# A change to a kernel

A Trainium2 kernel in raw Bass. Each change is traced through the code before it is run; then its result is given, and at the end why.

## The inputs

From the reference program:

~~~python
D_MODEL = 2048
BATCH = 1
SEQ = 256
DEPTH = 2
DEC_BATCH = 8
DEC_SEQ = 8
PAST_LEN = 2048
PAGE_SIZE = 128
BRANCH = D_MODEL // 2
N_BRANCH = 3
A_HEADS = 16
A_KV_HEADS = 4
A_HEAD_DIM = BRANCH // A_HEADS
A_GROUP = A_HEADS // A_KV_HEADS
WINDOW = 128
ROPE_THETA = 10000.0
POOL_WINDOWS = (2, 4, 8, 16)
POOL_GROUPS = 4
POOL_GROUP_DIM = BRANCH // POOL_GROUPS
POOL_HIST = 15
C_HEADS = 4
C_KEY = BRANCH // 2
C_DK = C_KEY // C_HEADS
C_DV = BRANCH // C_HEADS
C_GATE_RANK = 16
C_GATE_TAU = 16.0
GLA_CHUNK = 64
EPS = 1e-6
SPLITS = (BRANCH, A_KV_HEADS * A_HEAD_DIM, A_KV_HEADS * A_HEAD_DIM, BRANCH,
          BRANCH, BRANCH,
          C_KEY, C_KEY, BRANCH, C_GATE_RANK, BRANCH,
          N_BRANCH * D_MODEL)
IN_COLS = sum(SPLITS)
kernel_name = 'hybrid_swa_pool_gla_gated_step'
_drawn_inputs = setup_inputs
def setup_inputs(seed: int = 0) -> dict:
    key = jax.random.key(seed)
    ks = jax.random.split(key, 20)
    f32 = jnp.float32
    nrm = lambda k, shape: jax.random.normal(k, shape, dtype=f32)
    return {
        'x_prompt': nrm(ks[0], (BATCH, SEQ, D_MODEL)),
        'x_sample': nrm(ks[1], (DEC_BATCH, DEC_SEQ, D_MODEL)),
        'cache_a_k': nrm(ks[2], (DEPTH, DEC_BATCH, WINDOW, A_KV_HEADS, A_HEAD_DIM)),
        'cache_a_v': nrm(ks[3], (DEPTH, DEC_BATCH, WINDOW, A_KV_HEADS, A_HEAD_DIM)),
        'state_pool': nrm(ks[4], (DEPTH, DEC_BATCH, POOL_HIST, BRANCH)),
        'state_gla': nrm(ks[5], (DEPTH, DEC_BATCH, C_HEADS, C_DK, C_DV)),
        'norm_g': 1.0 + 0.02 * nrm(ks[6], (DEPTH, D_MODEL)),
        'w_in': nrm(ks[7], (DEPTH, D_MODEL, IN_COLS)) * D_MODEL ** -0.5,
        'q_norm_g': 1.0 + 0.02 * nrm(ks[8], (DEPTH, A_HEAD_DIM)),
        'k_norm_g': 1.0 + 0.02 * nrm(ks[9], (DEPTH, A_HEAD_DIM)),
        'sinks': nrm(ks[10], (DEPTH, A_HEADS)),
        'w_pool': nrm(ks[11], (DEPTH, POOL_GROUPS, POOL_GROUP_DIM, POOL_GROUP_DIM)) * POOL_GROUP_DIM ** -0.5,
        'pool_scale': 1.0 + 0.02 * nrm(ks[12], (DEPTH, BRANCH)),
        'w_gate_lr': nrm(ks[13], (DEPTH, C_GATE_RANK, C_KEY)) * C_GATE_RANK ** -0.5,
        'b_gate': 0.1 * nrm(ks[14], (DEPTH, C_KEY)),
        'gla_norm_g': 1.0 + 0.02 * nrm(ks[15], (DEPTH, C_DV)),
        'w_branch': nrm(ks[16], (DEPTH, N_BRANCH, BRANCH, D_MODEL)) * BRANCH ** -0.5,
        'w_out': nrm(ks[17], (DEPTH, D_MODEL, D_MODEL)) * D_MODEL ** -0.5,
    }
def setup_inputs(seed=0):
    import zlib
    import numpy as np
    out = dict(_drawn_inputs(seed))
    spreads = {}
    factors = {'q_norm_g': 58.575, 'sinks': 32.271, 'pool_scale': 7.561, 'gla_norm_g': 6.427}
    for name, (base, spread) in spreads.items():
        noise = np.random.default_rng([zlib.crc32(name.encode()), seed]).standard_normal(out[name].shape)
        drawn = base * np.exp(spread * noise) if base else spread * noise
        out[name] = __import__('jax').numpy.asarray(drawn.astype(out[name].dtype))
    for name, factor in factors.items():
        out[name] = (out[name] * factor).astype(out[name].dtype)
    return out
~~~

## The kernel

This version passes the check below. Parts that the changes do not touch are left out, as marked.

~~~python
from contextlib import ExitStack
import concourse.bass as bass
from concourse import mybir
F32 = mybir.dt.float32
F32R = mybir.dt.float32r
BF16 = mybir.dt.bfloat16
U8 = mybir.dt.uint8
ALU = mybir.AluOpType
ACT = mybir.ActivationFunctionType
AX = mybir.AxisListType
P = 128
DEPTH = 2
D = 2048
BRANCH = 1024
SEQ = 256
NB = 8
TS = 8
SMP = NB * TS
TOK = SEQ + SMP
KT_D = D // P
WINDOW = 128
HEADS = 16
KVH = 4
HD = 64
GH = 4
DK = 128
DV = 256
# ... lines 28 to 32 left out
G_CQ, G_CK, G_CV, G_U, G_BZ, G_K, G_V, G_Q, G_CZ, G_AZ = 0, 2, 4, 8, 12, 16, 17, 18, 22, 26
# ... lines 34 to 50 left out
LR_GROUP = LR_AT // 4
C_COS, C_SIN, C_IDENT, C_BLOCK, C_KEEP, C_INVC, C_BSEL, C_END = 0, 320, 640, 768, 896, 1216, 1280, 1288
R_NG, R_QG, R_KG, R_SINK, R_SSINK, R_PS, R_BG, R_GG, R_END = 0, 16, 17, 18, 34, 35, 43, 47, 49
SAMPLE_AT = (53, 55, 57, 59, 61, 63, 65, 66)
def half_head(k):
    return divmod(k, GH)
def state_no(k):
    half, h = half_head(k)
    return 2 * h + half
NEAR = 6
POOL_AT = (40, 44, 47, 52)
def near_chunks(k):
    return 3 if k <= 3 else 2
def near_width(k):
    return 16 if k else 32
def side_steps():
    at = {}
    def put(beat, name, k, banks):
        at.setdefault(beat, []).append((name, k, banks))
    put(10, "gate", 0, (0, 1, 2, 3))
    for k in range(8):
        put(19 + 2 * k, "level", k, (k % 2,) if k < NEAR else (0, 1))
    for k in range(4):
        put(22 + 4 * k, "v_turn_prompt", k, (3,))
        put(23 + 4 * k, "v_turn_sample", k, (3,))
    put(38, "k_turn", 0, (0, 1, 2))
    for k in range(4):
        put(POOL_AT[k], "pool", k, (2, 3))
    put(41, "first_chunk", 0, (0, 1, 2, 3))
    put(45, "second_chunk", 0, (0, 1, 2, 3))
    for k in range(8):
        put(SAMPLE_AT[k], "sample_gla", k, (0, 1, 3))
    put(67, "sample_out", 0, (2,))
    for k in range(2):
        put(69 + 2 * k, "gla_norm", k, (0, 1))
    put(72, "k_norm", 0, (2, 3))
    put(75, "kv_turn", 0, (2, 3))
    for k in range(4):
        put(79 + 4 * k, "q_norm", k, (2, 3))
    for j in range(8):
        n, banks = (83 + 4 * j, (0, 1)) if j < 3 else (93 + 2 * (j - 3), ((2, 3), (0, 1))[(j - 3) % 2])
        put(n, "scores", j, banks)
        put(n + 2, "p_turn", j, banks)
        put(n + 3, "pv", j, banks)
    for k in range(4):
        n = 103 + 2 * k
        put(n, "sample_scores", k, (k % 2,))
        put(n + 2, "sample_p_turn", k, (k % 2,))
        put(n + 3, "sample_pv", k, (2,))
    return at
STEPS = side_steps()
ORDER = [(n, k) for b in sorted(STEPS) for n, k, _ in STEPS[b]]
BANKS = {(n, k): banks for b in STEPS for n, k, banks in STEPS[b]}
STEP_NO = {s: i for i, s in enumerate(ORDER)}
N_STEPS = len(ORDER)
SQUARES_AT = {70: ("k_norm", 0)}
SQUARES_AT.update({77 + 4 * k: ("q_norm", k) for k in range(4)})
ROPE_END = {75: ("k_norm", 0), 81: ("q_norm", 0)}
ROPE_END.update({82 + 4 * k: ("q_norm", k) for k in range(1, 4)})
TAKE = {g: first_beat(g) + 3 for g in range(N_IN)}
TAKE.update({g: first_beat(g) + 4 for g in range(G_CZ, G_AZ + 1)})
TAKE.update({27: 115, 28: 118})
RMS_BEAT = 5
TAKE[0] = RMS_BEAT + 1
FIRST = 4
WARM = 20
def squares_at(beat):
    return {2: (0, 1, 2), 3: (3, 4, 5), 4: (6, 7)}.get(beat, ())
def scored_at(beat):
    return any(n in ("scores", "sample_scores") for n, _, _ in STEPS.get(beat, ()))
TAKEN_AT = {b: g for g, b in TAKE.items()}
GATED = [g for g in range(N_IN) if G_BZ <= g < G_K or g >= G_CZ]
def gated_at(beat, stage):
    wait = {G_AZ: 2}
    return [g for g in GATED if TAKE[g] + wait.get(g, 0) + stage == beat and g != GATED[-1]]
STACK_AT = (39, 40, 47, 48)
def state_load(l, k):
    per_layer = len(range(k % STATES, 8, STATES))
    return per_layer * l + k // STATES + 1
def slot_banks(j):
    return BANKS[("scores", j)]
def trunk(nc, ins, outs):
    with ExitStack() as ctx:
        def sem(name):
            return ctx.enter_context(nc.semaphore(name))
        top = [nc.sbuf_base + 64 - nc.sbuf_base % 64]
        def place(name, shape, dt=F32, at=None):
            size = {F32: 4, F32R: 4, BF16: 2, U8: 1}[dt]
            for s in shape[1:]:
                size *= s
            if at is None:
                at = top[0]
                top[0] += -(-size // 64) * 64
            return nc.alloc_sbuf_tensor_at(name, shape, dt, offset=at)
        xg_hi = place("xg_hi", [P, KT_D, TOK], F32R)
        xg_lo = place("xg_lo", [P, KT_D, TOK], F32R)
        mix0 = top[0]
        mg_hi = place("mg_hi", [P, KT_D, TOK], F32R)
        mg_lo = place("mg_lo", [P, KT_D, TOK], F32R)
        br0 = top[0]
        T1 = TOK * 4
        part_b, part_c, part_a = br0, br0 + 16 * T1, br0 + 32 * T1
        top[0] += 48 * T1
        br_hi = [None] * 3
        br_lo = [None] * 3
        for n, at in ((BR_B, part_b), (BR_C, part_c), (BR_A, part_a)):
            br_hi[n] = place(f"branch_hi{n}", [P, 8, TOK], F32R, at=at)
            br_lo[n] = place(f"branch_lo{n}", [P, 8, TOK], F32R, at=at + 8 * T1)
        raw0 = top[0]
        raw = [place(f"raw{i}", [P, 1024]) for i in range(RAWS)]
        w_lo = [place(f"w_lo{i}", [P, 1024], F32R, at=raw0 + 4096 * i) for i in range(RAWS)]
        w_hi = [place(f"w_hi{i}", [P, 1024], F32R) for i in range(HIS)]
        const = place("const", [P, C_END])
# ... lines 164 to 195 left out
        s1 = place("s1", [P, GH, DV], at=mix0 + 24 * T1)
# ... lines 197 to 200 left out
        sums = place("sums", [P, 2, EXT], at=part_b + 3648)
# ... lines 202 to 206 left out
        k_sel = place("k_sel", [P, 4, DK], F32R, at=part_c + 12288 + 6144)
        k_stack = place("k_stack", [P, 2, GH * DK], F32R, at=mix0 + 28 * T1)
        o_tok = place("o_tok", [P, 2, 256], at=top[0])
        v_stack = [place("v_stack0", [P, 1024], F32R), place("v_stack1", [P, 1024], F32R, at=att0)]
# ... lines 211 to 220 left out
        state = place("state", [P, STATES, 4, DV], at=part_a)
# ... lines 222 to 227 left out
        side = ctx.enter_context(nc.psum_tensor("side", [P, 4, 512], F32))
# ... lines 229 to 269 left out
        def wait_mark(e, *key):
            s, v = marks[key]
            e.wait_ge(s, v)
        class Counted:
# ... lines 274 to 282 left out
            def mark(self, *key):
                marks[key] = (self.s, self.value())
# ... lines 285 to 318 left out
        def _(dve):
# ... lines 320 to 341 left out
            def wait_step(l, name, k):
                dve.wait_ge(step_done, N_STEPS * l + STEP_NO[(name, k)] + 1)
# ... lines 344 to 400 left out
            def pool_pair(l, gi, G, end):
# ... lines 402 to 407 left out
                for t in range(2):
# ... lines 409 to 411 left out
                    last = dve.tensor_tensor(out, ps[:, t, SEQ:TOK].rearrange("p (b t) -> p b t", t=TS),
                                             rstd[:, SEQ:TOK].rearrange("p (b t) -> p b t", t=TS), ALU.mult)
                    if t == 0:
                        v(last)
                last.then_inc(main_free, 1)
                settle_group(G)
                marks[("ext_full", l, gi)] = (main_free, G + 1)
                src, step = ext, 1
                for i in range(gi + 1):
                    n = 2 * step - 1
                    dst = (sums, sums2)[i % 2]
                    tt(dst[:, :, n:EXT], src[:, :, n:EXT], src[:, :, n - step:EXT - step], ALU.add)
                    src, step = dst, 2 * step
# ... lines 425 to 439 left out
            def gated_parts(g):
                n, g0, o = ((BR_B, G_BZ, o_ab) if g < G_K else (BR_C, G_CZ, o_c) if g < G_AZ else (BR_A, G_AZ, o_ab))
# ... lines 442 to 447 left out
            def gate_product(l, g):
                n, o, i = gated_parts(g)
                if g == G_AZ:
# ... lines 451 to 487 left out
            def level_prep(l, k):
                B = LEVELS[k - 1]
                e4, n = segs(lev_e, B)
                b4, _ = segs(cb, B)
# ... lines 492 to 496 left out
            def level_scale(l, k):
                B = LEVELS[k - 1]
# ... lines 499 to 502 left out
            def level_take(l, k):
                wait_step(l, "level", k)
                B = LEVELS[k - 1]
# ... lines 506 to 512 left out
            def near_take(l, k):
                wait_step(l, "level", k)
                B = LEVELS[k - 1] if k else 0
                b0, = BANKS[("level", k)]
# ... lines 517 to 567 left out
            def sample_sel(l, k):
# ... lines 569 to 573 left out
                v(dve.tensor_tensor(k_sel[0:96, :, :], src, sel, ALU.mult))
                v.mark("k_sel", l, k)
# ... lines 576 to 587 left out
            def stack_low(l, n):
# ... lines 589 to 594 left out
                else:
                    out = slice(32 * (1 - half), 32 * (1 - half) + 32)
                    v(dve.tensor_tensor(v_stack[half][out, :], v_gla[rows, 2, :],
                                        v_stack[half][rows, :].bitcast(F32), ALU.subtract))
# ... lines 599 to 625 left out
            def rope_end(l, name, k):
# ... lines 627 to 630 left out
                if name == "q_norm":
# ... lines 632 to 638 left out
            def prompt_softmax(l, j):
                p, small = probs[j % 2], smalls[j % 2]
                b0, b1 = slot_banks(j)
                wait_step(l, "scores", j)
# ... lines 643 to 670 left out
            def sample_softmax(l, k):
                p, small = probs[k % 2], smalls[k % 2]
                b0, = BANKS[("sample_scores", k)]
                wait_step(l, "sample_scores", k)
# ... lines 675 to 701 left out
            def vector_probs(l, beat):
                for name, k, _ in STEPS.get(beat, ()):
                    if name == "scores":
                        prompt_probs(l, k)
                    elif name == "sample_scores":
                        sample_probs(l, k)
            def vector_softmax(l, beat):
                for name, k, _ in STEPS.get(beat, ()):
                    if name == "scores":
                        prompt_softmax(l, k)
                    elif name == "sample_scores":
                        sample_softmax(l, k)
            def vector_part(l, beat):
# ... lines 715 to 744 left out
                if beat - 1 in SQUARES_AT:
                    dve.wait_ge(squares_hi, 5 * l + sorted(SQUARES_AT).index(beat - 1) + 1)
# ... lines 747 to 752 left out
                if TAKEN_AT.get(beat, G_CZ) < G_CZ:
# ... lines 754 to 762 left out
                for name, k, _ in STEPS.get(beat, ()):
# ... lines 764 to 780 left out
                    elif name in ("k_norm", "q_norm"):
                        rope_pair(l, name, k)
                if TAKEN_AT.get(beat, 0) >= G_CZ:
# ... lines 784 to 883 left out
        def _(act):
# ... lines 885 to 917 left out
            def wait_step(l, name, k):
                act.wait_ge(step_done, N_STEPS * l + STEP_NO[(name, k)] + 1)
            def vec(*key):
                wait_mark(act, *key)
# ... lines 922 to 944 left out
            def ext_fill(l, gi):
# ... lines 946 to 950 left out
                for t in range(2):
                    a(act.activation(ext[:, t, 0:HIST], hist[:, 2 * gi + t, 0:HIST], ACT.Copy))
                    last = act.activation(
                        ext[:, t, HIST + SEQ:EXT].rearrange("p (b t) -> p b t", t=HIST + TS)[:, :, 0:HIST],
                        hist[:, 2 * gi + t, HIST:].rearrange("p (b t) -> p b t", t=HIST), ACT.Copy)
                    if t == 0:
                        a(last)
                give(last)
# ... lines 959 to 961 left out
                for t in range(2):
                    a(act.activation(hist[:, 2 * gi + t, 0:HIST], ext[:, t, SEQ:SEQ + HIST], ACT.Copy))
                    a(act.activation(
                        hist[:, 2 * gi + t, HIST:].rearrange("p (b t) -> p b t", t=HIST),
                        ext[:, t, HIST + SEQ:EXT].rearrange("p (b t) -> p b t", t=HIST + TS)[:, :, TS:], ACT.Copy))
                a.mark("hist", l, gi)
            def gate_high(l, g):
                n, g0 = (BR_B, G_BZ) if g < G_K else (BR_C, G_CZ) if g < G_AZ else (BR_A, G_AZ)
                i = 2 * (g - g0)
                vec("gated", l, g)
                act.activation(br_hi[n][:, i:i + 2, :], ta[:, :, :], ACT.Copy).then_inc(gated_hi, 1)
            def gate_take(l, g):
                if G_U <= g < G_BZ:
                    hist_take(l, g - G_U)
                if g in GATED:
                    if g < G_CZ:
                        vec("taken", l, g)
                        act.activation(tc[:, :, :], ta[:, :, :], ACT.Sigmoid).then_inc(gate_sigmoid, 1)
                        table[0] = None
                    else:
                        use_table(EXP_TANH_TABLE)
                        vec("taken", l, g)
                        act.activation(tc[:, :, :], ta[:, :, :], ACT.Tanh, scale=0.5).then_inc(gate_sigmoid, 1)
                if g == GATED[-1]:
                    gate_high(l, g)
            def scalar_part(l, beat):
                if l == 0:
                    for j in squares_at(beat):
                        first_squares(j)
                if beat == RMS_BEAT:
                    act.wait_ge(rms_done, l + 1)
                    marks[("rms_taken", l, 0)] = inverse_root(rstd[:, :], rms_psum, 1.0 / D)
                if beat == 35:
                    vec("end_gap", l, 0)
                    give(act.activation(lev_e[:, :, :], lev_e[:, :, :], ACT.Exp))
                if beat in (35, 38, 42, 46):
                    ext_fill(l, {35: 0, 38: 1, 42: 2, 46: 3}[beat])
                if TAKEN_AT.get(beat, G_CZ) < G_CZ:
                    gate_take(l, TAKEN_AT[beat])
                for name, k, banks in STEPS.get(beat, ()):
                    if name == "gate":
                        use_ln_exp()
                        vec("gate_in", l, 0)
                        a(act.activation(lev_e[:, :, :], lev_q[:, :, :], ACT.Abs))
                        a.settle()
                        a(act.activation(lev_e[:, :, :], lev_e[:, :, :], ACT.Exp, scale=-1.0))
                        a.settle()
                        act.activation(lev_e[:, :, :], lev_e[:, :, :], ACT.Ln, bias=1.0).then_inc(softplus_done, 1)
                    elif name == "v_turn_prompt":
                        wait_step(l, name, k)
                        a(act.activation(v_gla[:, 0:2, 256 * k:256 * k + 256],
                                         side[:, 3, :].rearrange("p (c n) -> p c n", c=2), ACT.Copy))
                        a.mark(name, l, k)
                    elif name == "v_turn_sample":
                        wait_step(l, name, k)
                        a(act.activation(v_gla[0:SMP, 2, 256 * k:256 * k + 256], side[0:SMP, 3, 0:256], ACT.Copy))
                        a.mark(name, l, k)
                    elif name == "k_turn":
                        wait_step(l, name, k)
                        for c in range(2):
                            a(act.activation(ko_tok[:, c, :], side[:, c, :], ACT.Copy))
                        a(act.activation(ko_tok[0:SMP, 2, :], side[0:SMP, 2, :], ACT.Copy))
                        a.settle()
                        a.mark(name, l, k)
                    elif name == "first_chunk":
                        wait_step(l, name, k)
                        a(act.activation(s1[:, :, :], side[:, 0:2, :].rearrange("p b (h n) -> p (b h) n", h=2), ACT.Copy))
                        a(act.activation(o_c[:, :, 0:P], side[:, 2:4, :].rearrange("p b (c n) -> p (b c) n", c=4),
                                         ACT.Copy))
                        a.mark(name, l, k)
                    elif name == "second_chunk":
                        wait_step(l, name, k)
                        a(act.activation(o_c[:, :, P:SEQ], side[:, 0:2, :].rearrange("p b (c n) -> p (b c) n", c=4),
                                         ACT.Copy))
                        a.mark(name, l, k)
                    elif name == "sample_gla" and k % GH == GH - 1:
                        half = k // GH
                        wait_step(l, name, k)
                        a(act.activation(o_tok[:, half, :], side[:, 3, 256 * half:256 * half + 256], ACT.Copy))
                        a.mark("sample_tok", l, half)
                    elif name == "sample_out":
                        wait_step(l, name, k)
                        a(act.activation(o_c[:, :, SEQ:TOK], side[:, 2, :].rearrange("p (c n) -> p c n", c=8), ACT.Copy))
                        a.settle()
                        a.mark(name, l, k)
                    elif name == "gla_norm":
                        wait_step(l, name, k)
                        if k:
                            vec("gla_scaled", l, 0)
                        marks[("gla_ms", l, k)] = inverse_root(tb[:, :, :], side[:, 0:2, 0:TOK], 1.0 / DV)
                    elif name in ("k_norm", "q_norm"):
                        wait_step(l, name, k)
                        if name == "k_norm":
                            vec("gla_scaled", l, 1)
                        marks[("head_ms", l, (name, k))] = inverse_root(tb[:, :, :], side[:, 2:4, 0:TOK], 1.0 / HD)
                    elif name == "kv_turn":
                        wait_step(l, name, k)
                        act.wait_ge(s2_out, 16 * l + 16)
                        a(act.activation(v_tok[:, 0:2, :], side[:, 2, :].rearrange("p (c n) -> p c n", c=2), ACT.Copy))
                        a(act.activation(v_tok[0:SMP, 2, :], side[0:SMP, 3, 0:256], ACT.Copy))
                        a.mark(name, l, k)
                    elif name == "scores":
                        p, small = probs[k % 2], smalls[k % 2]
                        use_exp()
                        vec("masked", l, k)
                        for i in range(4):
                            lo, n = ((0, 256), (384, 256), (256, 128), (640, 128))[i]
                            a(act.activation(p[:, lo:lo + n], p[:, lo:lo + n], ACT.Exp, bias=small[:, 4 + i:5 + i],
                                             accum_out=small[:, 12 + i:13 + i]))
                        act.activation(small[:, 20:24], small[:, 8:12], ACT.Exp).then_inc(exps_done, 1)
                    elif name == "p_turn":
                        wait_step(l, name, k)
                        a(act.activation(probs[k % 2][:, :].rearrange("p (h k) -> p h k", h=2),
                                         side[:, banks[0]:banks[0] + 2, 0:384], ACT.Copy))
                        a.mark(name, l, k)
                    elif name == "pv":
                        wait_step(l, name, k)
                        a(act.activation(o_ab[:, k, 0:SEQ].rearrange("p (c t) -> p c t", c=2),
                                         side[:, banks[0]:banks[0] + 2, 384:512], ACT.Copy))
                        a.mark(name, l, k)
                    elif name == "sample_scores":
                        p, small = probs[k % 2], smalls[k % 2]
                        use_exp()
                        vec("sample_masked", l, k)
                        for i in range(2):
                            a(act.activation(p[:, 192 * i:192 * i + 192], p[:, 192 * i:192 * i + 192], ACT.Exp,
                                             bias=small[:, 4 + i:5 + i], accum_out=small[:, 12 + i:13 + i]))
                        act.activation(small[:, 20:22], small[:, 8:10], ACT.Exp).then_inc(exps_done, 1)
                    elif name == "sample_p_turn":
                        wait_step(l, name, k)
                        s3 = side[:, banks[0], :].rearrange("p (b n) -> p b n", b=4)
                        p3 = probs[k % 2][:, 0:512].rearrange("p (b n) -> p b n", b=4)
                        a(act.activation(p3[:, 0:2, :], s3[:, 0:2, :], ACT.Copy))
                        a(act.activation(p3[0:SMP, 2:4, :], s3[0:SMP, 2:4, :], ACT.Copy))
                        a.mark(name, l, k)
                    elif name == "sample_pv" and k == 3:
                        wait_step(l, name, k)
                        give(act.activation(o_ab[:, :, SEQ:TOK], side[:, 2, :].rearrange("p (c n) -> p c n", c=8),
                                            ACT.Copy))
                        marks[(name, l, k)] = (act_given, given[0])
                for g in gated_at(beat, 1):
                    gate_high(l, g)
                if TAKEN_AT.get(beat, 0) >= G_CZ:
                    gate_take(l, TAKEN_AT[beat])
                if beat in STACK_AT:
                    n = STACK_AT.index(beat)
                    half = n % 2
                    rows = slice(32 * half, 32 * half + 32)
                    if n < 2:
                        a(act.activation(k_stack[0:32, half, :], ko_tok[rows, 2, :], ACT.Copy))
                        last = act.activation(k_stack[32:64, half, :], ko_tok[rows, 2, :], ACT.Copy)
                    else:
                        a(act.activation(v_stack[half][rows, :], v_gla[rows, 2, :], ACT.Copy))
                        last = act.activation(v_stack[half][64:96, :], v_gla[rows, 2, :], ACT.Copy)
                    last.then_inc(stack_hi, 1)
                for k in range(1, 8):
                    if beat == 17 + 2 * k:
                        B = LEVELS[k - 1]
# ... lines 1120 to 1169 left out
        def _(sp):
            for Q in range(BEATS * DEPTH):
# ... lines 1172 to 1178 left out
                for name, k, _ in STEPS.get(Q % BEATS - RAWS, ()):
                    if name in ("k_norm", "q_norm"):
# ... lines 1181 to 1193 left out
        def _(pool):
# ... lines 1195 to 1210 left out
            for l in range(DEPTH):
# ... lines 1212 to 1223 left out
                for k in range(1, 8):
                    B = LEVELS[k - 1]
# ... lines 1226 to 1244 left out
                    wait_mark(pool, "sample_state", l, k)
                    load(outs["state_s"][l, state_no(k)], state[:, k % STATES, :, :], state_out[k % STATES])
                    if 1 <= k and k - 1 + STATES < 8:
                        m = k - 1
                        pool.wait_ge(state_out[m % STATES], 16 * state_load(l, m))
                        load(state[:, m % STATES, :, :], ins["state"][l, state_no(m + STATES)], state_in[m % STATES])
                for m in range(8 - STATES, 8):
                    pool.wait_ge(state_out[m % STATES], 16 * state_load(l, m))
                load(cache_k[:, :, :, :], ins["cache_k"][l], caches_in)
                load(cache_v[:, :, :], ins["cache_v"][l], caches_in)
                wait_mark(pool, "roped", l, ("k_norm", 0))
                load(outs["k_new"][l], k_a[:, :, P:TOK], kv_out)
                s, n = marks[("taken", l, G_V)]
                pool.wait_ge(s, n)
                load(outs["v_new"][l], tb[:, :, P:SEQ], kv_out)
                wait_mark(pool, "kv_turn", l, 0)
                load(outs["new_v_s"][l, :, WINDOW - TS:WINDOW, :], v_tok[0:SMP, 2, :], kv_out)
                for j in range(8):
                    slot = (ta, tb)[j % 2]
                    if j < 2:
                        wait_mark(pool, "merged", l, PAIRS)
                    else:
                        pool.wait_ge(y_out[j % 2], 16 * (4 * l + (j - 2) // 2 + 1))
                        if l < DEPTH - 1:
                            wait_mark(pool, "xg", l + 1, j - 2)
                    load(slot[:, :, :], ins["x_pairs"][j] if l == 0 else ins["y_mid"][j], res_in[j % 2])
                    if 1 <= j < PAIRS - 1 or j == PAIRS - 1 and l < DEPTH - 1:
                        store_y(l, j - 1)
                if l < DEPTH - 1:
                    store_y(l, PAIRS - 1)
                    for i in range(2):
                        pool.wait_ge(y_out[i], 64 * (l + 1))
            pool.wait_ge(hist_out, 16 * DEPTH)
            pool.wait_ge(s2_out, 16 * DEPTH)
            pool.wait_ge(kv_out, 48 * DEPTH)
            pool.wait_ge(window_out, 32 * DEPTH)
        @block.tensor
        def _(pe):
            def free_banks(l, step):
                i = STEP_NO[step]
                for b in BANKS[step]:
                    for m in range(i - 1, i - 1 - N_STEPS, -1):
                        s = ORDER[m % N_STEPS]
                        if b in BANKS[s]:
                            ll = l + (m // N_STEPS)
                            if ll >= 0 and s in READ_BY:
                                for key in READ_BY[s]:
                                    wait_mark(pe, key[0], ll, key[1])
                            break
            READ_BY = {("gate", 0): [("gate_in", 0)], ("k_turn", 0): [("k_turn", 0)],
                       ("first_chunk", 0): [("first_chunk", 0)],
                       ("second_chunk", 0): [("second_chunk", 0), ("second_state", 0)],
                       ("kv_turn", 0): [("kv_turn", 0)], ("k_norm", 0): [("head_ms", ("k_norm", 0))]}
            for k in range(8):
                READ_BY[("level", k)] = [("att", k)]
                READ_BY[("sample_gla", k)] = [("sample_state", k)]
                READ_BY[("scores", k)] = [("masked", k)]
                READ_BY[("p_turn", k)] = [("p_turn", k)]
                READ_BY[("pv", k)] = [("pv", k)]
            READ_BY[("sample_gla", GH - 1)].append(("sample_tok", 0))
            READ_BY[("sample_gla", 7)].append(("sample_tok", 1))
            READ_BY[("sample_out", 0)] = [("sample_out", 0)]
            for k in range(4):
                READ_BY[("v_turn_prompt", k)] = [("v_turn_prompt", k)]
                READ_BY[("v_turn_sample", k)] = [("v_turn_sample", k)]
                READ_BY[("pool", k)] = [("pooled", k)]
                READ_BY[("q_norm", k)] = [("head_ms", ("q_norm", k))]
                READ_BY[("sample_scores", k)] = [("sample_masked", k)]
                READ_BY[("sample_p_turn", k)] = [("sample_p_turn", k)]
            READ_BY[("sample_pv", 3)] = [("sample_pv", 3)]
            for k in range(2):
                READ_BY[("gla_norm", k)] = [("gla_ms", k)]
            def mm(out, lhsT, rhs, start=True, stop=True):
                return pe.matmul(out, lhsT, rhs, start=start, stop=stop)
            def turn(out, src):
                return pe.transpose(out, src, ident[0:src.shape[0], 0:src.shape[0]])
            def rank_products(Q, G, k0, first, last):
                out = main[:, 2 * (G % 2), 0:TOK]
                for s in range(2):
                    pe.wait_ge(lo_ready, Q * 2 + (s + 1))
                    for kk in range(4):
                        k, c = k0 + 4 * s + kk, 512 * s + P * kk
                        both = w_hi[Q % HIS][:, c:c + P]
                        mm(out, both, xg_hi[:, k, :], first and s == 0 and kk == 0, False)
                        ins_ = mm(out, both, xg_lo[:, k, :], False, last and s == 1 and kk == 3)
                    ins_.then_inc(half_used, 1)
            def block_products(Q, G, tiles, hi, lo, k0, first, last, opening=None):
                base = 2 * (G % 2)
                for s in range(2):
                    wh, wl = w_hi[Q % HIS], w_lo[Q % RAWS]
                    if opening is not None:
                        wait_mark(pe, "xg", opening, k0 // 2 + s)
                    pe.wait_ge(lo_ready, Q * 2 + (s + 1))
                    pairs = [(kk, t) for kk in range(2) for t in range(tiles)]
                    if Q == BEATS * DEPTH - 1:
                        pairs.sort(key=lambda pair: pair[1])
                    for kk, t in pairs:
                        k = k0 + 2 * s + kk
                        c = 512 * s + kk * 256 + t * P
                        out = main[:, base + t, 0:TOK]
                        st = first and s == 0 and kk == 0
                        sp_ = last and s == 1 and kk == 1
                        mm(out, wh[:, c:c + P], hi[:, k, :], st, False)
                        mm(out, wh[:, c:c + P], lo[:, k, :], False, False)
                        ins_ = mm(out, wl[:, c:c + P], hi[:, k, :], False, sp_)
# ... lines 1350 to 1352 left out
            def side_step(l, name, k, banks):
                free_banks(l, (name, k))
                wm = lambda *key: wait_mark(pe, *key)
                if name == "gate":
# ... lines 1357 to 1359 left out
                    for h in range(GH):
                        rows = slice(2 * RANK * h, 2 * RANK * h + 2 * RANK)
                        last = mm(side[:, h, 0:TOK], w_gate[rows, :], ta[rows, 0, :])
                elif name == "level":
# ... lines 1364 to 1371 left out
                    if k < NEAR:
                        w = near_width(k)
                        for c in range(near_chunks(k)):
                            for h in range(GH):
                                for j in range(4 if c < 2 else 2):
# ... lines 1377 to 1381 left out
                                    last = mm(side[32 * j:32 * j + 32, banks[0], at:at + w], kk[:, h, lo:lo + 32], q)
                    else:
                        for c in range(2):
                            lo = P * c
                            for h in range(GH):
                                q = odd_blocks(qq[:, h:h + 1, :], LEVELS[k - 1], lo, lo + P)
                                last = mm(side[:, c, 64 * h:64 * h + 64], kk[:, h, lo:lo + P],
                                          q.rearrange("p h a b -> p (h a) b"))
                elif name == "v_turn_prompt":
                    wm("taken", l, G_CV + k)
                    for c in range(2):
                        for t in range(2):
                            last = turn(side[:, 3, 256 * c + P * t:256 * c + P * t + P],
                                        o_c[:, 2 * k + t, P * c:P * c + P])
                elif name == "v_turn_sample":
                    for t in range(2):
                        last = turn(side[0:SMP, 3, P * t:P * t + P], o_c[:, 2 * k + t, SEQ:TOK])
                elif name == "k_turn":
                    wm("carry", l, 0)
                    for h in range(GH):
                        for c in range(2):
                            turn(side[:, c, DK * h:DK * h + DK], lev_k[:, h, P * c:P * c + P])
                        last = turn(side[0:SMP, 2, DK * h:DK * h + DK], lev_k[:, h, SEQ:TOK])
                elif name == "pool":
                    wm("diff", l, k)
                    pe.wait_ge(w_pool_in, 16 * l + 16)
                    for t in range(2):
                        for c in range(2):
                            last = mm(side[:, 2 + t, 0:TOK], w_pool[:, 2 * k + c, P * t:P * t + P], diff[:, c, :],
                                      c == 0, c == 1)
                elif name == "first_chunk":
                    wm("k_turn", l, 0)
                    wm("v_turn_sample", l, 3)
                    wm("att", l, 7)
                    for h in range(GH):
                        mm(side[:, h // 2, 256 * (h % 2):256 * (h % 2) + 256], ko_tok[:, 0, DK * h:DK * h + DK],
                           v_gla[:, 0, DV * h:DV * h + DV])
                    for c in range(8):
                        last = mm(side[:, 2 + c // 4, P * (c % 4):P * (c % 4) + P], v_gla[:, 0, P * c:P * c + P],
                                  att_p[:, 0, P * (c // 2):P * (c // 2) + P])
                elif name == "second_chunk":
                    wm("first_chunk", l, 0)
                    for c in range(8):
                        h, out = c // 2, side[:, c // 4, P * (c % 4):P * (c % 4) + P]
                        mm(out, v_gla[:, 1, P * c:P * c + P], att_p[:, 1, P * h:P * h + P], True, False)
                        mm(out, s1[:, h, P * (c % 2):P * (c % 2) + P], lev_q[:, h, P:SEQ], False, True)
                    for h in range(GH):
                        last = mm(side[:, 2 + h // 2, 256 * (h % 2):256 * (h % 2) + 256],
                                  ko_tok[:, 1, DK * h:DK * h + DK], v_gla[:, 1, DV * h:DV * h + DV])
                elif name == "sample_gla":
                    half, h = half_head(k)
                    pe.wait_ge(state_in[k % STATES], 16 * state_load(l, k))
                    wm("k_sel", l, k)
                    if h == 0:
                        wm("queries", l, half)
                    for b in range(4):
                        mm(side[32 * b:32 * b + 32, 3, 256 * half:256 * half + 256],
                           q_pad[:, P * h + 32 * b:P * h + 32 * b + 32], state[:, k % STATES, b, :],
                           h == 0, h == GH - 1)
                    for b in range(4):
                        last = mm(side[:, b // 2, 256 * (b % 2):256 * (b % 2) + 256], k_sel[0:96, b, :],
                                  v_stack[half][0:96, DV * h:DV * h + DV])
                elif name == "sample_out":
                    wm("sample_tok", l, 1)
                    for c in range(8):
                        pe.matmul(side[:, 2, SMP * c:SMP * c + SMP], v_gla[0:SMP, 2, P * c:P * c + P],
                                  att_s[0:SMP, SMP * (c // 2):SMP * (c // 2) + SMP], start=c == 0, stop=False,
                                  skip_group_check=True)
                    pick = ident.rearrange("p (j h t) -> p h j t", j=4, h=GH)
                    o4 = side[:, 2, :].rearrange("p (h c n) -> p h c n", h=GH, c=2)
                    for half in range(2):
                        for c in range(2):
                            out = o4[:, :, c, 32 * half:32 * half + 32].rearrange("p h (j t) -> p h j t", j=4)
                            last = pe.matmul(out, o_tok[:, half, P * c:P * c + P], pick, start=False, stop=True,
                                             skip_group_check=True)
                elif name == "gla_norm":
                    wm("squares", l, k)
                    for i in range(2):
                        last = mm(side[:, i, 0:TOK], ones[:, :], squares[:, 2 * i, :])
                elif name in ("k_norm", "q_norm"):
                    wm("squares_low", l, (name, k))
                    for t in range(2):
                        mm(side[:, 2 + t, 0:TOK], head_ones_r[:, :], sq_hi[:, t, :], True, False)
                        last = mm(side[:, 2 + t, 0:TOK], head_ones_r[:, :], sq_lo[:, t, :], False, True)
                elif name == "kv_turn":
                    wm("taken", l, G_V)
                    for t in range(2):
                        for c in range(2):
                            turn(side[:, 2, 256 * c + P * t:256 * c + P * t + P], tb[:, t, P * c:P * c + P])
                        last = turn(side[0:SMP, 3, P * t:P * t + P], tb[:, t, SEQ:TOK])
                elif name == "scores":
                    wm("roped", l, ("q_norm", k // 2))
                    kt = k // 4
                    for i in range(2):
                        rows = slice(HD * i, HD * i + HD)
                        mm(side[:, banks[i], 0:256], q_a[rows, k, P:SEQ], k_a[rows, kt, 0:SEQ])
                    for i in range(2):
                        rows = slice(HD * i, HD * i + HD)
                        last = mm(side[:, banks[i], 256:384], q_a[rows, k, 0:P], k_a[rows, kt, 0:P])
                elif name == "p_turn":
                    wm("probs", l, k)
                    for i in range(2):
                        for c in range(3):
                            last = turn(side[:, banks[i], P * c:P * c + P],
                                        probs[k % 2][:, 384 * i + P * c:384 * i + P * c + P])
                elif name == "pv":
                    wm("p_turn", l, k)
                    wm("kv_turn", l, 0)
                    p = probs[k % 2]
                    for block in range(3):
                        for i in range(2):
# ... lines 1493 to 1496 left out
                            out = side[rows, banks[0 if block == 2 else 1], 384:512]
                            last = mm(out, v_kv, p_t, block != 1, block != 0)
                elif name == "sample_scores":
                    pe.wait_ge(caches_in, 32 * l + 32)
                    for b in range(2):
                        queries = [q_s[:, i, 2 * k + b, :, :, :].rearrange("p j g t -> p (j g t)") for i in range(2)]
                        out = [side[64 * i:64 * i + 64, banks[0], 192 * b:192 * b + 192] for i in range(2)]
                        for i in range(2):
                            mm(out[i][:, 0:WINDOW], queries[i], cache_k[:, i, 2 * k + b, :])
                        for i in range(2):
                            last = mm(out[i][:, WINDOW:], queries[i], k_a[:, i, SEQ:TOK])
                elif name == "sample_p_turn":
                    wm("sample_probs", l, k)
                    p = probs[k % 2]
                    for b in range(2):
                        turn(side[:, banks[0], P * b:P * b + P], p[:, 192 * b:192 * b + WINDOW])
                        last = turn(side[0:SMP, banks[0], 256 + P * b:384 + P * b], p[:, 192 * b + WINDOW:192 * b + 192])
                elif name == "sample_pv":
                    wm("sample_p_turn", l, k)
# ... lines 1516 to 1525 left out
                    for kv in range(KVH):
                        n = TS * 2 * k
                        out = o4[kv % 2][:, 4 * (kv // 2):4 * (kv // 2) + 4, n:n + 2 * TS]
                        last = pe.matmul(out.rearrange("p j (b t) -> p j b t", b=2), v_tok[0:SMP, 2, HD * kv:HD * kv + HD],
                                         both[:, kv], start=False, stop=True, skip_group_check=True)
                last.then_inc(step_done, 1)
# ... lines 1532 to 1535 left out
            for _ in range(WARM):
                mm(side[:, 3, 0:P], ones[:, :], ones[:, :])
            for l in range(DEPTH):
                for beat in range(IN_BEATS):
# ... lines 1540 to 1552 left out
                    if beat == RMS_BEAT:
# ... lines 1554 to 1556 left out
                        mm(rms_psum, ones[:, :], sq_sum[:, :]).then_inc(rms_done, 1)
                    for name, k, banks in STEPS.get(beat, ()):
                        side_step(l, name, k, banks)
                wait_mark(pe, "branch", l, G_AZ - 1)
# ... lines 1561 to 1613 left out
def kernel(**inputs):
# ... lines 1615 to 1618 left out
    x = {n: np.asarray(a) for n, a in inputs.items()}
# ... lines 1620 to 1659 left out
    feeds = {
# ... lines 1661 to 1670 left out
        "state": x["state_gla"].reshape(DEPTH, 2, 4, GH, DK, DV).transpose(0, 3, 1, 4, 2, 5).reshape(DEPTH, 8, DK, 4, DV),
# ... lines 1672 to 1676 left out
    shapes = {"y": (PAIRS, P, 2, TOK), "k_new": (DEPTH, P, 2, P + SMP), "v_new": (DEPTH, P, 2, P),
              "k_window": (DEPTH, NB, WINDOW - TS, 256), "new_v_s": (DEPTH, NB, WINDOW, 256),
              "hist": (DEPTH, P, 8, (1 + NB) * HIST), "state_p": (DEPTH, DK, GH, DV), "state_s": (DEPTH, 8, DK, 4, DV)}
    nc = bacc.Bacc("TRN2", target_bir_lowering=False, num_devices=1)
    arrays = {f"in_{n}": np.ascontiguousarray(a) for n, a in feeds.items()}
    ins = {n: nc.dram_tensor(f"in_{n}", a.shape, mybir.dt.from_np(a.dtype), kind="ExternalInput").ap()
           for n, a in feeds.items()}
    ins["y_mid"] = nc.dram_tensor("y_mid", (PAIRS, P, 2, TOK), F32, kind="Internal").ap()
    outs = {n: nc.dram_tensor(f"out_{n}", s, F32, kind="ExternalOutput").ap() for n, s in shapes.items()}
    trunk(nc, ins, outs)
    r = run_bass_kernel_spmd(nc, [arrays], core_ids=[0]).results[0]
    o = {n: np.asarray(r[f"out_{n}"]).reshape(s) for n, s in shapes.items()}
# ... lines 1689 to 1694 left out
    ss = o["state_s"].reshape(DEPTH, GH, 2, DK, 4, DV).transpose(0, 2, 4, 1, 3, 5).reshape(DEPTH, NB, GH, DK, DV)
# ... lines 1696 to 1698 left out
~~~

## The check

Each version is built for the chip and then run in the instruction-level simulator with its race detector on. The run must end, and the outputs must be finite and agree with the reference within bounds. A version can fail by a data race, a semaphore race, a deadlock, NaN or inf, wrong values, a read of memory that it has not written, or a refusal by the build. The simulator fills memory that was never written with NaN and refuses most reads of bytes that still belong to an earlier tile.

## Change 1, to the kernel above

~~~diff
--- before.py
+++ after.py
@@ -1439,8 +1439,8 @@
                            q_pad[:, P * h + 32 * b:P * h + 32 * b + 32], state[:, k % STATES, b, :],
                            h == 0, h == GH - 1)
                     for b in range(4):
-                        last = mm(side[:, b // 2, 256 * (b % 2):256 * (b % 2) + 256], k_sel[0:96, b, :],
-                                  v_stack[half][0:96, DV * h:DV * h + DV])
+                        last = mm(side[:, b // 2, 256 * (b % 2):256 * (b % 2) + 256], k_sel[32 * (b % 3):32 * (b % 3) + 32, b, :],
+                                  v_stack[half][32 * (b % 3):32 * (b % 3) + 32, DV * h:DV * h + DV])
                 elif name == "sample_out":
                     wm("sample_tok", l, 1)
                     for c in range(8):
~~~

### Trace

1. The diff has one hunk, in the second loop of the TensorE step `sample_gla`. The operands `k_sel[0:96, b, :]` and `v_stack[half][0:96, DV * h:DV * h + DV]` become 32-row slices starting at partition `32 * (b % 3)`. The output `side[:, b // 2, 256 * (b % 2):256 * (b % 2) + 256]` (banks 0 and 1), the flags, the waits and `step_done` are unchanged.

2. The loop by hand, for k = 0 (half 0, h 0):
- b = 0: rows 0:32, bank 0, columns 0:256.
- b = 1: rows 32:64, bank 0, columns 256:512.
- b = 2: rows 64:96, bank 1, columns 0:256.
- b = 3: rows 0:32, bank 1, columns 256:512.

For k = 3 the moving columns are 768:1024 of `v_stack[0]`; for k = 7 the same columns of `v_stack[1]`. The rows and banks are the same on all eight steps.

3. Are the operands legal? Both are F32R in SBUF. lhsT is [32, 128] (`k_sel` is `[P, 4, DK]`), rhs is [32, 256], and both start on the same partition, 0, 32 or 64. The Trainium skill, "TensorE: Matmul & The Clock Gate", requires the tile position to match operand starts at 0/32/64/96, which holds. The output is 128 partitions by 256 fp32 columns, half a bank. Whether the builder adds a rule for float32r row tiles, the Trainium skill does not say.

4. Are the rows written before the read? `v(dve.tensor_tensor(k_sel[0:96, :, :], src, sel, ALU.mult))` covers all of rows 0:96, behind `wm("k_sel", l, k)`. For `v_stack[0]`, ScalarE writes rows 0:32 and 64:96 at beat 47 and `stack_low` writes rows 32:64. For `v_stack[1]`, ScalarE writes 32:64 and 64:96 at beat 48 and `stack_low` writes 0:32. Each new read is a subset of the old read, so no unwritten byte is touched and the existing waits still cover it.

5. Do the two matmuls of a bank disturb each other's written-bits? `mm` defaults to `start=True, stop=True`, so each is a group of one. The matmul for b = 1 clears the bits of bank 0 but leaves the data of columns 0:256, and nothing accumulates there afterwards. This closes.

6. Can two writes collide in one bank? Before, all four matmuls used rows 0:96, one row tile. Now b = 0 (row tile 0) and b = 1 (row tile 32) both write bank 0 on all 128 partitions, so in all four quadrants. Likewise b = 2 (row tile 64) and b = 3 (row tile 0) both write bank 1. The loop has no wait between them; only `last.then_inc(step_done, 1)` follows. The Trainium skill, "PSUM — Partial Sum Buffer", states that different row tiles may not access one bank at the same time, that software must synchronise them, and that such a pair raises the collision error at four or more fp32 columns. Matmuls start and end in program order, but those in distinct row groups overlap, starting about 4 ns apart. With 256 columns each, b = 0 and b = 1 overlap in bank 0. Disjoint columns do not help, because the unit is bank by quadrant.

7. How does the other printed code place row tiles? `gate` writes `side[:, h, 0:TOK]`, one bank per row slice `h`, and `scores` writes `side[:, banks[i], ...]` for rows `HD * i`. Each row tile there gets its own bank; the changed loop is the printed place that breaks this. The first meeting is layer 0, beat `SAMPLE_AT[0]` = 53.

8. What of the values? The 96 rows hold a split product. For half 0, v rows are high, low, high. `k_stack` rows 0:32 and 32:64 are both the high part; the write of rows 64:96 is in lines left out. For half 0, b = 1 now multiplies k high by the residual `v_gla - v_stack` alone, which is tiny against the true update. For half 1 the residual sits in rows 0:32, so b = 0 and b = 3 lose their main term. The update, marked `sample_state` and stored through `outs["state_s"]`, is therefore far from the reference in at least three of eight batches, on every schedule.

9. Remaining places: the first loop writes bank 3 from full-height operands and is unchanged. The instruction count, `step_done` values and `free_banks` waits stay as before, so no semaphore race or deadlock follows. All products are of finite written data, so no NaN arises.

10. Two faults are certain from the printed lines. The bank conflict of step 6 occurs during the run, at beat 53 of layer 0, with no wait on any schedule. The wrong `state_s` of step 8 shows only when outputs are compared at the end. The conflict comes first, so the forecast is a PSUM bank conflict between the row-tile matmuls b = 0 and b = 1 in bank 0; should the detector let that pair through, wrong values follow.

Verdict before the run: it fails with a data race (chance of passing: 2 in 100).

### Result

The version failed with a data race.

~~~text
PsumBankConflict: PSUM bank conflict (core 0): PE WRITE(side) and the earlier PE WRITE(side) both use PSUM bank 4, partitions 0-31, and nothing orders them: the earlier instruction is PE instruction #1634 and engine PE is only synchronized with PE instructions through #1605. PSUM collision: two Tensor Engine matmuls from different row tiles (stationary operands at SBUF partitions 0 and 32, tiling mode 32x128) write the same PSUM bank quadrant (partitions 0-127 and 0-127) without ordering. The PE array runs different row tiles of one tiling mode concurrently; on trn2 this is NRT error 1004 (PSUM_COLLISION) at 4 or more fp32 columns per matmul and silently wrong sums at 1-2 columns.
Prior Instruction I-12563 :  PE Matmult out=[dt.float32@side_set:[[2048, 128], [1, 256]]] in=[dt.float32r@v_stack0_116_set:[[1024, 32], [1, 256]], dt.float32r@k_sel_113_set:[[512, 32], [1, 128]]] start_tensor_calc=True stop_tensor_calc=True tile_size=(32, 128) tile_position=(0, 0) 
Current Instruction I-12564 :  PE Matmult out=[dt.float32@side_set+256:[[2048, 128], [1, 256]]] in=[dt.float32r@v_stack0_116_set+32768:[[1024, 32], [1, 256]], dt.float32r@k_sel_113_set+16512:[[512, 32], [1, 128]]] start_tensor_calc=True stop_tensor_calc=True tile_size=(32, 128) tile_position=(32, 0) 
~~~

## Trying a fix

Steps 6 and 8 found both faults. I-12563 is b = 0 (position 0), I-12564 is b = 1 (position 32, `side_set+256`). Waits alone would leave values wrong: each b needs all three 32-row slices summed, with row tiles ordered by completion.

~~~diff
--- before.py
+++ after.py
@@ -134,4 +134,5 @@
         def sem(name):
             return ctx.enter_context(nc.semaphore(name))
+        row_tile_done = sem("row_tile_done")
         top = [nc.sbuf_base + 64 - nc.sbuf_base % 64]
         def place(name, shape, dt=F32, at=None):
@@ -1439,7 +1440,14 @@
                            q_pad[:, P * h + 32 * b:P * h + 32 * b + 32], state[:, k % STATES, b, :],
                            h == 0, h == GH - 1)
-                    for b in range(4):
-                        last = mm(side[:, b // 2, 256 * (b % 2):256 * (b % 2) + 256], k_sel[32 * (b % 3):32 * (b % 3) + 32, b, :],
-                                  v_stack[half][32 * (b % 3):32 * (b % 3) + 32, DV * h:DV * h + DV])
+                    for r in range(3):
+                        if r:
+                            pe.wait_ge(row_tile_done, 16 * l + 2 * k + r)
+                        for b in range(4):
+                            last = pe.matmul(side[:, b // 2, 256 * (b % 2):256 * (b % 2) + 256],
+                                             k_sel[32 * r:32 * r + 32, b, :],
+                                             v_stack[half][32 * r:32 * r + 32, DV * h:DV * h + DV],
+                                             start=r == 0 and b % 2 == 0, stop=r == 2, skip_group_check=True)
+                        if r < 2:
+                            last.then_inc(row_tile_done, 1)
                 elif name == "sample_out":
                     wm("sample_tok", l, 1)
~~~

Every batch again sums rows 0:96, as three 32-row tiles. A completion wait parts the tiles; two increments per step give 16 per layer, matching the waits. Only b = 0 and 2 of the first tile clear bits, so b = 1 and 3 first overwrite, then add, as in `sample_out`. The `step_done` count is unchanged. The main risks are the added semaphore and the interleaved groups; both follow printed patterns, so a pass is likely. Chance of passing: 88 in 100.

The patched version passed the check.

The run confirms that three 32-row tiles per batch, parted by completion waits, pass the race detector and the value comparison in the simulator; the patched version was not run on a chip. The patch cures the collision and sums rows 0:96 again. It gives up the `b % 3` rotation and any overlap between row tiles, and issues twelve matmuls per step in place of four. No run tested the waits and the summing separately.

## Why change 1 failed

The rule is the one that the message and the Trainium skill, "PSUM — Partial Sum Buffer", both state: row tiles of one tiling mode run concurrently and must not write one bank quadrant unsynchronised, even in disjoint columns. Before the change all four matmuls read rows 0:96 from one row position, and matmuls start and end in program order. On trn2 both sources give error 1004 at four or more columns, and each matmul here has 256, so the fault is one that a chip would meet.

The trace in hindsight. Step 6 decided it and named the reported pair. The result settles the doubt of step 3: the build accepted float32r operands with `tile_size=(32, 128)`. It also settles step 10's "should the detector let that pair through": it did not. Step 8 rested on left-out lines for `src`, `sel` and rows 64:96 of `k_stack`. Its three batches (b = 1 for half 0, b = 0 and 3 for half 1) were never compared with the reference with the rows dropped: the first run stopped at the conflict, and the patched version sums all three slices, so its pass does not test them. Step 10 therefore overstates when it calls this second fault certain from the printed lines. Step 7's row slices for `gate` rested on left-out `RANK`; the banks `side[:, h]` are printed. The message names `v_stack0`, which fits half 0 and likely beat 53.

To carry over. When a change narrows matmul operands to row slices that fall in different row tiles, list each matmul's row position against its PSUM bank and quadrants; two row tiles of one tiling mode that write one bank quadrant with nothing ordering them can collide, even in disjoint columns.
